# A change to a kernel

A Trainium2 kernel in raw Bass. Each change is traced through the code before it is run; then its result is given, and at the end why.

## The inputs

From the reference program:

~~~python
D_MODEL = 1024
BATCH = 1
SEQ = 256
DEPTH = 1
HEAD_DIM = 64
HEADS_PER_GROUP = 4
ATTN_GROUPS = ((128, 1), (512, 4), (2048, 16))
N_ATTN_HEADS = HEADS_PER_GROUP * len(ATTN_GROUPS)
ATTN_WIDTH = N_ATTN_HEADS * HEAD_DIM
KEYS_PER_QUERY = ATTN_GROUPS[0][0] // ATTN_GROUPS[0][1] + 1
MAX_WINDOW = max(w for w, _ in ATTN_GROUPS)
Q_BLOCK = 128
NEG_INF = -1e30
CONV_CH = 512
CONV_WIDTH = 31
N_BRANCHES = 2
IN_COLS = 2 * CONV_CH + 3 * ATTN_WIDTH + N_BRANCHES * D_MODEL
REL_BUCKETS = 32
REL_MAX_DISTANCE = 2048
PEER_HEADS = 8
PEER_N_KEYS = 128
PEER_N_EXPERTS = PEER_N_KEYS * PEER_N_KEYS
PEER_KEY_DIM = 256
PEER_TOPK = 16
TOKEN_CHUNK = 128
EPS = 1e-6
kernel_name = "hybrid_conv_dilattn_peer_block"
_drawn_inputs = setup_inputs
def setup_inputs(seed: int = 0) -> dict:
    key = jax.random.key(seed)
    ks = jax.random.split(key, 20)
    f32 = jnp.float32
    nrm = lambda k, shape, s: jax.random.normal(k, shape, f32) * s
    L, D = DEPTH, D_MODEL
    return {
        "x": nrm(ks[0], (BATCH, SEQ, D), 1.0),
        "w_in": nrm(ks[1], (L, D, IN_COLS), D ** -0.5),
        "conv_b_glu": nrm(ks[2], (L, 2 * CONV_CH), 0.02),
        "conv_dw_w": nrm(ks[3], (L, CONV_WIDTH, 1, CONV_CH), CONV_WIDTH ** -0.5),
        "conv_dw_b": nrm(ks[4], (L, CONV_CH), 0.02),
        "conv_ln_g": 1.0 + nrm(ks[5], (L, CONV_CH), 0.02),
        "conv_ln_b": nrm(ks[6], (L, CONV_CH), 0.02),
        "conv_w_proj": nrm(ks[7], (L, CONV_CH, D), CONV_CH ** -0.5),
        "conv_b_proj": nrm(ks[8], (L, D), 0.02),
        "q_norm_g": 1.0 + nrm(ks[9], (L, HEAD_DIM), 0.02),
        "k_norm_g": 1.0 + nrm(ks[10], (L, HEAD_DIM), 0.02),
        "rel_bias": nrm(ks[11], (REL_BUCKETS, N_ATTN_HEADS), 0.5),
        "attn_w_proj": nrm(ks[12], (L, ATTN_WIDTH, D), ATTN_WIDTH ** -0.5),
        "mix_w_out": nrm(ks[13], (L, D, D), D ** -0.5),
        "norm1_g": 1.0 + nrm(ks[14], (L, D), 0.02),
        "norm2_g": 1.0 + nrm(ks[15], (L, D), 0.02),
        "peer_w_q": nrm(ks[16], (L, D, PEER_HEADS * PEER_KEY_DIM), D ** -0.5),
        "peer_sub_keys": nrm(ks[17], (L, PEER_HEADS, 2, PEER_N_KEYS, PEER_KEY_DIM // 2), (PEER_KEY_DIM // 2) ** -0.5),
        "peer_u": nrm(ks[18], (L, PEER_N_EXPERTS, D), D ** -0.5),
        "peer_v": nrm(ks[19], (L, PEER_N_EXPERTS, D), 0.5),
    }
def setup_inputs(seed=0):
    import zlib
    import numpy as np
    out = dict(_drawn_inputs(seed))
    spreads = {}
    factors = {'q_norm_g': 5.217, 'k_norm_g': 6.511}
    for name, (base, spread) in spreads.items():
        noise = np.random.default_rng([zlib.crc32(name.encode()), seed]).standard_normal(out[name].shape)
        drawn = base * np.exp(spread * noise) if base else spread * noise
        out[name] = __import__('jax').numpy.asarray(drawn.astype(out[name].dtype))
    for name, factor in factors.items():
        out[name] = (out[name] * factor).astype(out[name].dtype)
    return out
~~~

## The kernel

This version passes the check below. Parts that the changes do not touch are left out, as marked.

~~~python
from contextlib import ExitStack
import numpy as np
import concourse.bass as bass
from concourse import mybir
F32 = mybir.dt.float32
F32R = mybir.dt.float32r
U32 = mybir.dt.uint32
F16 = mybir.dt.float16
ALU = mybir.AluOpType
ACT = mybir.ActivationFunctionType
AX = mybir.AxisListType
P = 128
D = 1024
T = 256
KB = D // P
TC = T // P
CONV_CH, TAPS = 512, 31
CB = CONV_CH // P
HEADS, HD = 12, 64
SLOTS, GROUPS = 4, 3
AW = HEADS * HD
AB = AW // P
WINDOWS = ((128, 1), (512, 4), (2048, 16))
BUCKETS, MAX_DISTANCE = 32, 2048
# ... lines 25 to 29 left out
BW = 384
# ... lines 31 to 34 left out
RING = 4
LEAD = 3
CHUNK_STEPS = PH // 2 + 9
TOP_TILES = 48
EXP_TILE = 52
# ... lines 40 to 63 stand in the diff
            order.append((("v", (n - T_V) // 2) if (n - T_V) % 2 else None, n))
        else:
            order.append((("gate", n - T_GATE), n))
        order += [(("bias", h), None) for h in BIAS_AT.get(n, ())]
        if n == QSS_AT:
# ... lines 69 to 76 stand in the diff
        if n == LNVAR_AT:
            order.append((("lnvar",), None))
    for b in range(AB):
        order += [(("pT", 2 * b), None), (("pT", 2 * b + 1), None)]
        if b:
            order.append((("o", b - 1), None))
# ... lines 83 to 85 left out
    for b in range(KB):
# ... lines 87 to 89 left out
        last = AB * b + AB - 1
# ... lines 91 to 102 left out
BANK_OF = {job: i % 6 if i < _first_pT else (i - _first_pT) % 8 if i < _mix else 4 + (i - _mix + 2) % 4
# ... lines 104 to 112 left out
PAIRS = [(0, 2), (1, 3), (4, 6), (5, 7), (8, 10), (9, 11)]
C_N1, C_N2, C_GLU, C_DW, C_DWB = 0, 8, 16, 24, 24 + CB * TAPS
# ... lines 115 to 119 left out
N_COLS = C_KG + 1
def hybrid_block(nc, x_t, front, cols, rel_bias, onehot, sub_keys, u_tiles, v_tiles, out):
    bias_row = nc.dram_tensor("bias_row", (HEADS, BW), F32, kind="Internal").ap()
    toeplitz = nc.dram_tensor("toeplitz", (HEADS, P * BW), F32, kind="Internal").ap()
    with ExitStack() as ctx:
        def sb(name, shape, dt=F32, stack=ctx):
            return stack.enter_context(nc.sbuf_tensor(name, shape, dt))
        def sem(name):
            return ctx.enter_context(nc.semaphore(name))
        bank = [ctx.enter_context(nc.psum_tensor(f"bank{i}", [P, 512], F32)) for i in range(8)]
        raw = sb("raw", [P, RING, D])
        hi = sb("hi", [P, RING, D], F32R)
        lo = sb("lo", [P, RING, D], F32R)
        nrm = sb("nrm", [P, KB, 2, T], F32R)
        nrm_hi, nrm_lo = nrm[:, :, 0, :], nrm[:, :, 1, :]
# ... lines 135 to 139 left out
        ones = tmp("ones", [P, P])
        prm = tmp("prm", [P, N_COLS])
        relx = tmp("relx", [BUCKETS + 1, HEADS])
        kmask = tmp("kmask", [P, 2 * HEADS - 2])
# ... lines 144 to 146 left out
        sq = tmp("sq", [P, KB, T])
        rs = tmp("rs", [P, 2, 512])
        u_pad = tmp("u_pad", [P, CB, TAPS - 1 + T])
        sig = tmp("sig", [P, CB, T])
        acc = tmp("acc", [P, CB, T])
        qk = tmp("qk", [P, 2 * AB, T])
# ... lines 153 to 156 left out
        pT = tmp("pT", [P, 4, 3, P])
# ... lines 158 to 160 left out
        xg_hi, xg_lo = rounded[:, 0:KB, :], rounded[:, KB:2 * KB, :]
        stat = tmp("stat", [P, 16, TC * HEADS])
        resid = tmp("resid", [P, KB, T])
# ... lines 164 to 181 left out
        S = part(112, 16).rearrange("p (u n) -> p u n", n=NK)
# ... lines 183 to 195 left out
        gate = part(79, 1).rearrange("p (c n) -> p c n", c=TC)
        pickf = part(81, 4).rearrange("p (a t) -> p a t", a=4)
        zs = part(80, 1)[:, 0:3 * TC * PH].rearrange("p (a n) -> p a n", a=3)
        yout = part(0, 8)
        raw_in = [sem(f"raw_in{i}") for i in range(RING)]
        x_in = [sem(f"x_in{i}") for i in range(2)]
# ... lines 202 to 208 stand in the diff
        act_evac, dve_evac = sem("act_evac"), sem("dve_evac")
        const = sem("const")
        squared = sem("squared")
        pair_sums = sem("pair_sums")
        normed = sem("normed")
        nhi, nlo = sem("nhi"), sem("nlo")
        qk_sq = sem("qk_sq")
        gains_ready, rk_ready, rq_ready = sem("gains_ready"), sem("rk_ready"), sem("rq_ready")
        tap = sem("tap")
        score_max, exps, lns, wexp, scaled = sem("score_max"), sem("exps"), sem("lns"), sem("wexp"), sem("scaled")
        o_hi_ready = sem("o_hi_ready")
        centred, centred_sq, ln_out, silu, cu_h, cu_l, biased = [sem(s) for s in (
            "centred", "centred_sq", "ln_out", "silu", "cu_h", "cu_l", "biased")]
        gates_ready = sem("gates_ready")
        merged, m_hi, m_lo = sem("merged"), sem("m_hi"), sem("m_lo")
        chain = sem("chain")
        sc_ready = sem("sc_ready")
        crossed, added, gelu_done = sem("crossed"), sem("added"), sem("gelu_done")
        top_done, gexp, gate_ready, pick_T, pick_ready = [sem(s) for s in (
            "top_done", "gexp", "gate_ready", "pick_T", "pick_ready")]
        second, spread, gate_mm, gated = sem("second"), sem("spread"), sem("gate_mm"), sem("gated")
        blocks_free = sem("blocks_free")
        a_hi, a_lo = sem("a_hi"), sem("a_lo")
        y_began, y_first = sem("y_began"), sem("y_first")
        y_dve, y_act = sem("y_dve"), sem("y_act")
        def wait(eng, s, value):
            if not isinstance(value, int) or value > 0:
                eng.wait_ge(s, value)
        def freed(eng, job):
            wait(eng, dve_evac if freed_by_dve(job) else act_evac, FREED[job])
# ... lines 239 to 250 left out
        def split_hi(act_e, base, it, j):
            s = slot_of(base, j)
            wait_raw(act_e, base, it, j)
            if not (isinstance(it, int) and base + 4 * it + j < RING):
# ... lines 255 to 260 stand in the diff
        def wait_lo(eng, base, it, j):
            eng.wait_ge(lo_ready[slot_of(base, j)], uses(base, it, j))
        def split_lo(eng, base, it, j):
            s = slot_of(base, j)
# ... lines 265 to 270 stand in the diff
                job_done(eng, ("o", (h - 4) // 2))
            copy(pT[:, h % 4, :, :], bank[BANK_OF[("pT", h)]][:, 0:3 * P].rearrange("p (a n) -> p a n", a=3))\
                .then_inc(dve_evac if freed_by_dve(("pT", h)) else act_evac, 1)
        U0, V0 = N_FRONT, N_FRONT + N_U
        S_U, S_V = FRONT_STEPS, FRONT_STEPS + N_U
# ... lines 276 to 282 stand in the diff
                if not (isinstance(it, int) and base + 4 * it + j < RING):
                    wait_lo(sp, base - 4, it, j)
# ... lines 285 to 308 stand in the diff
                    freed(sp, ("score", 11))
                    sp.dma_start(skT, sub_keys).then_inc(sk_in, 16)
            with sp.Fori(0, N_U // RING) as it:
                for j in range(RING):
                    load(u_tiles[it * RING + j], U0, it, j)
            with sp.Fori(0, N_V // RING) as it:
                for j in range(RING):
                    load(v_tiles[it * RING + j], V0, it, j)
            for c in range(TC):
                sp.wait_ge(y_dve, c + 1)
                sp.wait_ge(y_act, c + 1)
                sp.dma_start(out[c], yout[:, c * D:(c + 1) * D]).then_inc(y_out, 16)
            sp.wait_ge(y_out, 16 * TC)
        @block.gpsimd
        def _(pool):
            pool.memset(relx[BUCKETS:BUCKETS + 1, :], NEG).then_inc(const, 1)
            pool.wait_ge(const, 1)
            pool.memset(ones[:, :], 1.0).then_inc(const, 1)
            pool.memset(ident[:, :], 0.0).then_inc(const, 1)
            pool.memset(u_pad[:, :, 0:TAPS - 1], 0.0).then_inc(const, 1)
            pool.memset(kmask[:, :], 0.0).then_inc(const, 1)
            pool.wait_ge(const, 5)
            for r in range(2):
                pool.memset(kmask[r * HD:(r + 1) * HD, HEADS - 2 + r:HEADS - 1 + r], 1.0).then_inc(const, 1)
# ... lines 333 to 337 left out
            def lo_of(g):
                if not by_dve(g, 0):
                    split_lo(pool, g, 0, 0)
# ... lines 341 to 343 left out
            pool.wait_ge(normed, 2 * KB)
            pool.iota(iota_nk[:, :, :], pattern=[[1, NK], [0, PAIR]], base=0, channel_multiplier=0,
                      allow_small_or_imprecise_dtypes=True).then_inc(const, 1)
            for base, tiles in ((U0 + LEAD, HALF), (G_SHARED, N_U + N_V - RING - HALF)):
                with pool.Fori(0, tiles // RING) as it:
                    for j in range(RING):
                        if not by_dve(base, j):
                            split_lo(pool, base, it, j)
        @block.scalar
# ... lines 353 to 378 stand in the diff
                a.wait_ge(score_max, s + 1)
                for h in PAIRS[pair]:
                    pr = p3[:, h, c * P:c * P + w]
                    col = c * HEADS + h
                    a.activation(pr, pr, ACT.Exp, bias=negm[:, col:col + 1],
                                 accum_out=lsum[:, col:col + 1]).then_inc(exps, 1)
            def evac_front(n):
                if n < T_QK:
                    if n % 2 == 0:
                        b = n // 2
                        freed(a, ("glu", n))
                        a.activation(sig[:, b, :], sig[:, b, :], ACT.Sigmoid,
                                     bias=prm[:, C_GLU + CB + b:C_GLU + CB + b + 1]).then_inc(sig_ready, 1)
                elif n < T_V:
# ... lines 393 to 397 left out
                    elif i == 0:
                        a.wait_ge(nhi, KB)
                        a.wait_ge(nlo, KB)
                    a.activation(sq[:, i % KB, :], b, ACT.Square).then_inc(qk_sq, 1)
                    a.copy(qk[:, i, :], b).then_inc(act_evac, 1)
                elif n >= T_GATE:
                    i = n - T_GATE
                    job_done(a, ("gate", i))
                    a.copy(gsig[:, i, :], bank[BANK_OF[("gate", i)]][:, 0:T]).then_inc(act_evac, 1)
                if T_V <= n < T_GATE and (n - T_V) % 2:
                    i = (n - T_V) // 2
                    job_done(a, ("v", i))
                    a.copy(v[:, :, T * i:T * (i + 1)], bank[BANK_OF[("v", i)]][:, :].rearrange(
                        "p (c n) -> p c n", c=TC)).then_inc(act_evac, 1)
                for h in BIAS_AT.get(n, ()):
                    bias_rows(h)
                if n == QSS_AT:
                    job_done(a, ("qss",))
                    a.activation(rq[:, :], bank[BANK_OF[("qss",)]][:, 0:TC * HEADS], ACT.Sqrt, bias=HD * EPS)\
                     .then_inc(act_evac, 1)
                if n == KSS_AT:
                    job_done(a, ("kss",))
# ... lines 420 to 428 stand in the diff
                    exp_of(i)
                if n == WEIGHTS_AT:
                    a.wait_ge(exps, TC * HEADS)
                    a.activation(lnl[:, :], lsum[:, :], ACT.Ln).then_inc(lns, 1)
                if n == WEIGHTS_AT + 1:
                    a.wait_ge(wexp, TC)
                    a.activation(ew[:, :], lse[:, :], ACT.Exp).then_inc(lns, 1)
                if n == LNSUM_AT + 1:
                    job_done(a, ("kss",))
                    a.wait_ge(centred, 1)
                    a.activation(sq[:, 0:CB, :], u_pad[:, :, 0:T], ACT.Square).then_inc(centred_sq, 1)
# ... lines 440 to 448 left out
            def copy_o(b):
                job_done(a, ("o", b))
                a.copy(o_hi[:, b, :], bank[BANK_OF[("o", b)]][:, 0:T]).then_inc(o_hi_ready, 1)
            for b in range(AB):
# ... lines 453 to 457 left out
                if b in (0, 1):
                    for i in (2 * b, 2 * b + 1):
                        a.activation(acc[:, i, :], acc[:, i, :], ACT.Silu, bias=prm[:, C_LNB + i:C_LNB + i + 1],
                                     scale=prm[:, C_LNG + i:C_LNG + i + 1]).then_inc(silu, 1)
                if b == 2:
                    a.wait_ge(silu, CB)
                    a.copy(cu_hi[:, :, :], acc[:, :, :]).then_inc(cu_h, 1)
# ... lines 465 to 468 left out
            for b in range(KB):
# ... lines 470 to 474 left out
                a.copy(nrm_hi[:, b, :], gsig[:, b, :]).then_inc(m_hi, 1)
            for b in range(KB):
                split_hi(a, T_MIX + b + LEAD, 0, 0)
                freed(a, ("mix", b))
                a.activation(sq[:, b, :], resid[:, b, :], ACT.Square).then_inc(squared, 1)
# ... lines 480 to 484 left out
            for u in range(HALVES):
                split_hi(a, T_WQ + u + LEAD, 0, 0)
                job_done(a, ("wq", u))
                a.copy(qT[:, u, :], bank[BANK_OF[("wq", u)]][:, 0:T]).then_inc(act_evac, 1)
# ... lines 489 to 508 left out
            def copy_cross(it, j):
                a.wait_ge(pe_step, it * 4 + (S_U + HALF + j + 1))
                a.wait_ge(gelu_done, it * 4 + (HALF + j - 1))
                a.copy(half_sum[:, j % 2, :], bank[4 + j % 2][:, T:2 * T]).then_inc(crossed, 1)
# ... lines 513 to 516 left out
            def a_split(base_i, it, j):
                wait(a, pe_step, it * 4 + (S_V + base_i + j - 3))
                a.copy(nrm_hi[:, (base_i + j) % RING, :], act[:, it * 4 + (base_i + j), :]).then_inc(a_hi, 1)
# ... lines 520 to 549 left out
            a.copy(yout[:, 512:D], bank[1][:, :]).then_inc(y_act, 1)
            a.wait_ge(pe_step, S_V + N_V)
            a.copy(yout[:, D + 512:2 * D], bank[3][:, :]).then_inc(y_act, 1)
        @block.vector
        def _(dve):
            links = [0]
            def link(ins):
                links[0] += 1
                ins.then_inc(chain, 1)
                dve.wait_ge(chain, links[0])
            def lo_of(g):
                if by_dve(g, 0):
                    split_lo(dve, g, 0, 0)
# ... lines 563 to 591 stand in the diff
            def glu(b):
                u = u_pad[:, b, TAPS - 1:]
                times_rs(2 * b + 1, u)
                freed(dve, ("glu", 2 * b + 1))
                dve.wait_ge(sig_ready, b + 1)
                dve.scalar_tensor_tensor(out=u, in0=u, scalar=prm[:, C_GLU + b:C_GLU + b + 1], in1=sig[:, b, :],
                                         op0=ALU.add, op1=ALU.mult).then_inc(glued, 1)
            def conv_tap(w):
                for b in range(CB):
# ... lines 601 to 603 left out
                    if w == 0:
                        dve.wait_ge(const, 4)
                        dve.wait_ge(glued, b + 1)
                        dve.tensor_scalar(part_sum, src, wt, prm[:, C_DWB + b:C_DWB + b + 1], ALU.mult, ALU.add)\
                           .then_inc(tap, 1)
                    else:
                        dve.wait_ge(tap, CB * (w - 1) + b + 1)
                        dve.scalar_tensor_tensor(out=acc[:, b, :] if w == TAPS - 1 else part_sum, in0=src, scalar=wt,
                                                 in1=part_sum, op0=ALU.mult, op1=ALU.add).then_inc(tap, 1)
            def k_norm(i):
                two = qk[:, AB + 2 * i:AB + 2 * i + 2, :].rearrange("p a t -> p (a t)")
                job_done(dve, ("kb", i))
                if i == 0:
                    dve.wait_ge(gains_ready, 1)
                dve.scalar_tensor_tensor(out=two, in0=two, scalar=gains[:, 0:1], in1=bank[BANK_OF[("kb", i)]][:, :],
                                         op0=ALU.mult, op1=ALU.mult).then_inc(dve_evac, 1)
            def score(s):
                c, pair = divmod(s, len(PAIRS))
# ... lines 622 to 624 left out
                for r, h in enumerate(PAIRS[pair]):
                    col = c * HEADS + h
# ... lines 627 to 635 left out
            def group_weights():
# ... lines 637 to 641 left out
                for c in range(TC):
                    l3 = lse[:, c * HEADS:(c + 1) * HEADS].rearrange("p (g s) -> p g s", g=GROUPS)
                    m3 = gmax[:, c * SLOTS:(c + 1) * SLOTS].unsqueeze(1).broadcast_to([P, GROUPS, SLOTS])
                    dve.tensor_tensor(l3, l3, m3, ALU.subtract).then_inc(wexp, 1)
            def group_factors():
# ... lines 647 to 650 left out
                for c in range(TC):
# ... lines 652 to 654 left out
                    link(dve.tensor_tensor(z3, l3, g3, ALU.mult))
                link(dve.reciprocal(fac[:, :], zz[:, :]))
                link(dve.tensor_tensor(fac[:, :], fac[:, :], ew[:, :], ALU.mult))
            def scale_probs(h):
                for c in range(TC):
                    pr = p3[:, h, c * P:(c + 1) * P + c * P]
# ... lines 661 to 676 stand in the diff
                    dve.wait_ge(const, 8)
                    dve.tensor_copy(ksel[:, :, :].rearrange("p b (r d) -> p b r d", r=2),
                                    ident[0:HEADS, 0:HEADS].rearrange("p (b r) -> p b r", r=2).unsqueeze(3)
                                    .broadcast_to([HEADS, AB, 2, HD])).then_inc(rk_ready, 1)
                if n == QSS_AT + 1:
                    freed(dve, ("qss",))
                    dve.reciprocal(rq[:, :], rq[:, :]).then_inc(rq_ready, 1)
# ... lines 684 to 692 stand in the diff
                for i in SCORES_AT.get(n - 1, ()):
# ... lines 694 to 708 stand in the diff
            def low_o(b):
                dve.wait_ge(o_hi_ready, b + 1)
                dve.tensor_tensor(o_lo[:, b, :], bank[BANK_OF[("o", b)]][:, 0:T], o_hi[:, b, :].bitcast(F32),
                                  ALU.subtract).then_inc(dve_evac, 1)
            freed(dve, ("lnvar",))
            link(dve.reciprocal(rs[:, 0, 0:T], rs[:, 0, 0:T]))
# ... lines 715 to 728 left out
            for b in range(KB):
# ... lines 730 to 733 left out
                dve.scalar_tensor_tensor(out=gsig[:, b, :], in0=bank[BANK_OF[("conv", b)]][:, 0:T],
                                         scalar=prm[:, C_BP + b:C_BP + b + 1], in1=gsig[:, b, :],
                                         op0=ALU.add, op1=ALU.mult).then_inc(dve_evac, 1)
            for b in range(KB):
# ... lines 738 to 741 left out
                dve.tensor_tensor(gsig[:, KB + b, :], bank[BANK_OF[("attn", b)]][:, 0:T], gsig[:, KB + b, :],
                                  ALU.mult).then_inc(dve_evac, 1)
                freed(dve, ("attn", b))
                dve.tensor_tensor(gsig[:, b, :], gsig[:, b, :], gsig[:, KB + b, :], ALU.add).then_inc(merged, 1)
                dve.wait_ge(m_hi, b + 1)
                dve.wait_ge(merged, b + 1)
                dve.tensor_tensor(nrm_lo[:, b, :], gsig[:, b, :], nrm_hi[:, b, :].bitcast(F32), ALU.subtract)\
                   .then_inc(m_lo, 1)
            for b in range(KB):
                lo_of(T_MIX + b + LEAD)
# ... lines 752 to 757 stand in the diff
            normalise(C_N2, 1, range(KB))
            for u in range(HALVES):
                lo_of(T_WQ + u + LEAD)
            dve.wait_ge(const, 9)
            def top16(pair):
# ... lines 763 to 852 left out
            def one_hots(half, it, g):
# ... lines 854 to 866 left out
                two = bass.ds(it * (2 * TOK // PAIR) + g * (TOK // PAIR), TOK // PAIR)
                dve.tensor_tensor(
# ... lines 869 to 871 left out
                    .broadcast_to([P, 2 * TOK // PAIR, HALF, PAIR]), ALU.mult).then_inc(spread, 1)
            def multiply(half, it, g):
                n = it * 2 + (half * GROUPS_N + g)
                wait(dve, gate_mm, n + 1)
# ... lines 876 to 879 left out
            def low_part(base_i, it, j):
                dve.wait_ge(a_hi, it * 4 + (base_i + j + 1))
                s = (base_i + j) % RING
                dve.tensor_tensor(nrm_lo[:, s, :], act[:, it * 4 + (base_i + j), :], nrm_hi[:, s, :].bitcast(F32),
                                  ALU.subtract).then_inc(a_lo, 1)
# ... lines 885 to 930 left out
        def _(pe):
            done = [0]
            def step(ins):
                done[0] += 1
                ins.then_inc(pe_step, 1)
            def start(job):
                before = [other for other in JOBS[:JOBS.index(job)] if BANK_OF[other] == BANK_OF[job]]
                if before:
                    freed(pe, before[-1])
                return bank[BANK_OF[job]]
# ... lines 941 to 951 left out
            def bias_row(h):
                b = start(("bias", h))
                step(pe.matmul(b[0:HEADS, 0:BW], relx[:, :], oneh[:, h, :], start=True, stop=True))
            pe.wait_ge(const, 2)
# ... lines 956 to 980 stand in the diff
                    parts_ready(k)
                    for b, n in zip(banks, tiles):
                        ins = product(b[:, 0:T], n % RING, [(k, k)], nrm_hi, nrm_lo, n, 0, 0,
                                      first=k == 0, last=k == KB - 1)
                        if k == KB - 1:
                            step(ins)
            def norm_ready(round_):
# ... lines 988 to 1002 stand in the diff
                for i in range(AB):
                    ins = pe.matmul(b[0:HEADS, 0:T], kmask[:, HEADS - 2 - 2 * i:2 * HEADS - 2 - 2 * i],
                                    sq[:, (AB + i) % KB, :], start=i == 0, stop=i == AB - 1)
                step(ins)
            def spread_k(i):
                b = start(("kb", i))
                pe.wait_ge(rk_ready, 2)
                for r in range(2):
                    ins = pe.matmul(b[:, r * T:(r + 1) * T], ksel[:, 2 * i + r, :], rk,
                                    start=r == 0, stop=True, skip_group_check=True)
                step(ins)
            def v_tile_of(n):
# ... lines 1015 to 1017 left out
                for m in range(KB // 2):
                    k = r * (KB // 2) + m
                    for c in range(TC):
                        for w_, x_ in ((hi, nrm_hi), (lo, nrm_hi), (hi, nrm_lo)):
                            ins = pe.matmul(b[:, c * T:(c + 1) * T], x_[:, k, c * P:(c + 1) * P],
                                            w_[:, n % RING, 2 * m * P:2 * (m + 1) * P],
# ... lines 1024 to 1044 stand in the diff
                    if n == T_QK:
                        pe.wait_ge(nlo, KB)
                    step(full(n, ("qk", n - T_QK)))
                elif n < T_GATE:
# ... lines 1049 to 1076 stand in the diff
                pe.wait_ge(scaled, 2 * h + 2)
                pe.wait_ge(const, 8)
                for r in range(3):
                    ins = pe.transpose(b[:, r * P:(r + 1) * P], p3[:, h, r * P:(r + 1) * P], ident[:, :])
                step(ins)
            freed(pe, ("v", AB // 2 - 1))
# ... lines 1083 to 1096 stand in the diff
                turn(2 * bl + 1)
                if bl:
                    attend(bl - 1)
            attend(AB - 1)
            pe.wait_ge(cu_l, 1)
# ... lines 1102 to 1106 left out
            for b_ in range(KB):
                b = start(("attn", b_))
                units = list(range(AB * b_, AB * b_ + AB))
                for tile in sorted({u // 8 for u in units}):
                    mine = [u for u in units if u // 8 == tile]
                    n = T_ATT + tile
                    ins = product(b[:, 0:T], n % RING, [(u % 8, u % AB) for u in mine], o_hi, o_lo, n, 0, 0,
                                  first=mine[0] == units[0], last=mine[-1] == units[-1])
                    if mine[-1] == units[-1] or mine[-1] % 8 == 7:
                        step(ins)
            two_tiles([("mix", 0), ("mix", 1)], [T_MIX, T_MIX + 1], lambda k: pe.wait_ge(m_lo, k + 1))
# ... lines 1118 to 1127 stand in the diff
                for k in range(KB):
                    ins = pe.matmul(bank[2 * c + k // 4][:, (k % 4) * P:(k % 4 + 1) * P], resid[:, k, c * P:(c + 1) * P],
                                    ident[:, :], start=k % 4 == 0, stop=False, skip_group_check=True)
            ins.then_inc(y_began, 1)
            two_tiles([("wq", 0), ("wq", 1)], [T_WQ, T_WQ + 1], norm_ready(1))
# ... lines 1133 to 1147 left out
            def u_tile(base_i, it, j):
                wait(pe, gelu_done, it * 4 + (base_i + j - 1))
# ... lines 1150 to 1229 left out
def bucket_rows():
# ... lines 1231 to 1236 left out
    rows = np.zeros((BUCKETS + 1, GROUPS, BW), np.float32)
    for g, (window, dilation) in enumerate(WINDOWS):
        valid = (n >= 0) & (n <= window) & (n % dilation == 0)
        rows[np.where(valid, bucket, BUCKETS), g, np.arange(BW)] = 1.0
    return rows
def kernel(**inputs):
# ... lines 1243 to 1249 left out
    glu = [b for pair in zip(range(CB, 2 * CB), range(CB)) for b in pair]
# ... lines 1251 to 1263 left out
    def col(x):
        return x.reshape(-1, P).T
    cols = np.concatenate([
# ... lines 1267 to 1289 left out
~~~

## The check

Each version is built for the chip and then run in the instruction-level simulator with its race detector on. The run must end, and the outputs must be finite and agree with the reference within bounds. A version can fail by a data race, a semaphore race, a deadlock, NaN or inf, wrong values, a read of memory that it has not written, or a refusal by the build. The simulator fills memory that was never written with NaN and refuses most reads of bytes that still belong to an earlier tile.

## Change 1, to the kernel above

~~~diff
--- before.py
+++ after.py
@@ -40,24 +40,27 @@
 PICK_TILE = 60
 HALF = NK // 2
 GATE_SCALE = 2.0 ** 15
-WARM_UP = 20
+WARM_UP = 19
 G_SHARED = N_FRONT + HALF + LEAD
 TOK = 8
 PAIR = 2
 GROUPS_N = T // TOK
-BIAS_AT = {1: (0, 1, 2)}
-QSS_AT, KSS_AT, KB_AT = 15, 20, 22
-SCORES_AT = {24: (0, 1), 25: (2, 3), 26: (4, 5), 27: (6,), 28: (7,), 29: (8,), 30: (9,), 31: (10,), 32: (11,)}
+BIAS_AT = {4: (0, 1, 2)}
+QSS_AT, KSS_AT, KB_AT = 16, 20, 22
+SCORES_AT = {24: (0, 1), 25: (2, 3), 26: (4, 5), 27: (6, 7), 29: (8, 9), 31: (10, 11)}
 LNSUM_AT, LNVAR_AT = 37, 40
 WEIGHTS_AT = 35
+NORM_AT = {3: (0, 1), 4: (2, 3), 5: (4, 5), 6: (6, 7)}
 TAPS_AT = {}
 for _w in range(TAPS):
     TAPS_AT.setdefault(T_QK + (_w * 4 // 5 if _w < 18 else 14 + _w - 17), []).append(_w)
 def jobs_in_order():
-    order = [(("ssq1",), None)]
+    order = []
     for n in range(T_CONV):
         if n < T_QK:
             order.append((("glu", n), n))
+            if n == 2:
+                order.append((("ssq1",), None))
         elif n < T_V:
             order.append((("qk", n - T_QK), n))
         elif n < T_GATE:
@@ -69,8 +72,8 @@
             order.append((("qss",), None))
         if n == KSS_AT:
             order.append((("kss",), None))
-        if n == KB_AT:
-            order += [(("kb", i), None) for i in range(AB // 2)]
+        if KB_AT <= n < KB_AT + AB // 2:
+            order.append((("kb", n - KB_AT), None))
         order += [(("score", i), None) for i in SCORES_AT.get(n, ())]
         if n == LNSUM_AT:
             order.append((("lnsum",), None))
@@ -202,7 +205,8 @@
         prm_in, rel_in, row_out, bias_out, bias_in, sk_in, y_out = [sem(s) for s in (
             "prm_in", "rel_in", "row_out", "bias_out", "bias_in", "sk_in", "y_out")]
         xhi, xlo = sem("xhi"), sem("xlo")
-        glu_scaled, sig_ready, glued = sem("glu_scaled"), sem("sig_ready"), sem("glued")
+        rs_ready, sig_ready, glued = sem("rs_ready"), sem("sig_ready"), sem("glued")
+        square_run, acc_pairs = sem("square_run"), sem("acc_pairs")
         hi_ready = sem("hi_ready")
         lo_ready = [sem(f"lo_ready{i}") for i in range(RING)]
         pe_step = sem("pe_step")
@@ -255,6 +259,8 @@
                 wait(act_e, pe_step, step_of(base - 4, it, j))
             act_e.copy(hi[:, s, :], raw[:, s, :]).then_inc(hi_ready, 1)
         def by_dve(base, j):
+            if base + j == 1:
+                return True
             if U0 + LEAD <= base + j < G_SHARED:
                 return False
             return slot_of(base, j) == 3 or (base + j >= G_SHARED and slot_of(base, j) == 1)
@@ -265,6 +271,11 @@
             eng.wait_ge(hi_ready, it * 4 + (base + j + 1))
             eng.tensor_tensor(lo[:, s, :], raw[:, s, :], hi[:, s, :].bitcast(F32), ALU.subtract)\
                .then_inc(lo_ready[s], 1)
+        def whole(k, round_):
+            if round_:
+                return sq[:, k, :]
+            i = 1 + k % 3
+            return bank[6 + i // 2][:, (i % 2) * T:(i % 2 + 1) * T]
         def copy_pT(eng, copy, h):
             job_done(eng, ("pT", h))
             if h >= 4:
@@ -276,7 +287,6 @@
         block = ctx.enter_context(nc.Block())
         @block.sync
         def _(sp):
-            sp.dma_start(prm[:, :], cols).then_inc(prm_in, 16)
             for r in range(2):
                 sp.dma_start(resid[:, 4 * r:4 * r + 4, :], x_t[:, 4 * r:4 * r + 4, :]).then_inc(x_in[r], 16)
             def load(src, base, it, j):
@@ -285,24 +295,24 @@
                 sp.dma_start(raw[:, slot_of(base, j), :], src).then_inc(raw_in[slot_of(base, j)], 16)
             for g in range(N_FRONT):
                 load(front[g], g, 0, 0)
-                if g == 1:
+                if g == 5:
                     sp.dma_start(oneh[:, :, :], onehot).then_inc(rel_in, 16)
                     sp.dma_start(relx[0:BUCKETS, :], rel_bias).then_inc(rel_in, 16)
-                if g == 6:
+                if g == 10:
                     freed(sp, ("bias", GROUPS - 1))
                     for i in range(GROUPS):
                         sp.dma_start(bias_row[SLOTS * i:SLOTS * (i + 1), :],
                                      p3[SLOTS * i:SLOTS * (i + 1), i, :]).then_inc(row_out, 16)
-                if g == 9:
+                if g == 13:
                     sp.wait_ge(row_out, 16 * GROUPS)
                     for i in range(GROUPS):
                         h = slice(SLOTS * i, SLOTS * (i + 1))
                         sp.dma_start(toeplitz[h, :].rearrange("h (p w) -> p h w", w=BW),
                                      bias_row[h, :].unsqueeze(0).broadcast_to([P, SLOTS, BW])).then_inc(bias_out, 16)
-                if g == 14:
+                if g == 18:
                     sp.wait_ge(bias_out, 16 * GROUPS)
-                if 14 <= g < 14 + HEADS // 2:
-                    for h in (2 * (g - 14), 2 * (g - 14) + 1):
+                if 18 <= g < 18 + HEADS // 2:
+                    for h in (2 * (g - 18), 2 * (g - 18) + 1):
                         sp.dma_start(bias[:, h, :], toeplitz[h, P - 1:P - 1 + P * (BW - 1)].rearrange(
                             "(p w) -> p w", w=BW - 1)[:, 0:T]).then_inc(bias_in, 16)
                 if g == T_MIX:
@@ -353,26 +363,30 @@
         def _(a):
             def split_norm(k, round_):
                 a.wait_ge(normed, KB * round_ + k + 1)
-                a.copy(nrm_hi[:, k, :], sq[:, k, :]).then_inc(nhi, 1)
+                a.copy(nrm_hi[:, k, :], whole(k, round_)).then_inc(nhi, 1)
             def bias_rows(h):
                 job_done(a, ("bias", h))
                 a.copy(p3[0:HEADS, h, :], bank[BANK_OF[("bias", h)]][0:HEADS, 0:BW]).then_inc(act_evac, 1)
+            a.dma_start(prm[:, :], cols).then_inc(prm_in, 16)
             a.preload_act_table(ACT.Sqrt)
             a.wait_ge(prm_in, 16)
-            for k in range(KB):
-                if k % 4 == 0:
-                    a.wait_ge(x_in[k // 4], 16)
+            a.wait_ge(x_in[0], 16)
+            for k in range(KB // 2):
                 a.activation(xg_hi[:, k, :], resid[:, k, :], ACT.Copy, scale=prm[:, C_N1 + k:C_N1 + k + 1])\
                  .then_inc(xhi, 1)
             split_hi(a, 0, 0, 0)
             split_hi(a, 1, 0, 0)
-            for r in range(2):
-                a.activation(sq[:, 4 * r:4 * r + 4, :], resid[:, 4 * r:4 * r + 4, :], ACT.Square)\
-                 .then_inc(squared, 1)
+            a.activation(sq[:, 0:4, :], resid[:, 0:4, :], ACT.Square).then_inc(squared, 1)
             split_hi(a, 2, 0, 0)
+            a.wait_ge(x_in[1], 16)
+            for i in range(2):
+                a.activation(bank[6 + i][:, :].rearrange("p (k t) -> p k t", t=T), resid[:, 4 + 2 * i:6 + 2 * i, :],
+                             ACT.Square).then_inc(squared, 1)
+            split_hi(a, 3, 0, 0)
             job_done(a, ("ssq1",))
             a.activation(rs[:, 0, 0:T], bank[BANK_OF[("ssq1",)]][:, 0:T], ACT.Sqrt, bias=EPS, scale=1.0 / D)\
              .then_inc(act_evac, 1)
+            a.preload_act_table(ACT.Sigmoid)
             def exp_of(s):
                 c, pair = divmod(s, len(PAIRS))
                 w = P * (c + 1)
@@ -420,9 +434,10 @@
                     a.activation(rk, bank[BANK_OF[("kss",)]][0:HEADS, 0:T], ACT.Sqrt, bias=EPS, scale=1.0 / HD)\
                      .then_inc(act_evac, 1)
             for n in range(T_CONV):
-                split_hi(a, n + LEAD, 0, 0)
-                if n in (2, 3):
-                    for k in range(4 * (n - 2), 4 * (n - 1)):
+                if n > 0:
+                    split_hi(a, n + LEAD, 0, 0)
+                if n in NORM_AT:
+                    for k in NORM_AT[n]:
                         split_norm(k, 0)
                 evac_front(n)
                 for i in SCORES_AT.get(n - 2, ()):
@@ -563,29 +578,47 @@
             def normalise(gain, round_, ks):
                 def lower(k):
                     dve.wait_ge(nhi, KB * round_ + k + 1)
-                    dve.tensor_tensor(nrm_lo[:, k, :], sq[:, k, :], nrm_hi[:, k, :].bitcast(F32), ALU.subtract)\
+                    dve.tensor_tensor(nrm_lo[:, k, :], whole(k, round_), nrm_hi[:, k, :].bitcast(F32), ALU.subtract)\
                        .then_inc(nlo, 1)
+                inv = rs[:, 0, 0:T] if round_ else bank[6][:, 0:T]
                 for k in ks:
-                    dve.scalar_tensor_tensor(out=sq[:, k, :], in0=resid[:, k, :], scalar=prm[:, gain + k:gain + k + 1],
-                                             in1=rs[:, 0, 0:T], op0=ALU.mult, op1=ALU.mult).then_inc(normed, 1)
+                    if round_ == 0:
+                        dve.wait_ge(rs_ready, 2)
+                        wait(dve, nlo, k - 2)
+                    dve.scalar_tensor_tensor(out=whole(k, round_), in0=resid[:, k, :],
+                                             scalar=prm[:, gain + k:gain + k + 1],
+                                             in1=inv, op0=ALU.mult, op1=ALU.mult).then_inc(normed, 1)
                     if k > ks[0]:
                         lower(k - 1)
                 lower(ks[-1])
-            dve.wait_ge(prm_in, 16)
-            for k in range(KB):
+            def x_lo(k):
                 dve.wait_ge(xhi, k + 1)
                 dve.scalar_tensor_tensor(out=xg_lo[:, k, :], in0=resid[:, k, :], scalar=prm[:, C_N1 + k:C_N1 + k + 1],
                                          in1=xg_hi[:, k, :].bitcast(F32), op0=ALU.mult, op1=ALU.subtract)\
                    .then_inc(xlo, 1)
-            for r in range(2):
-                dve.wait_ge(squared, r + 1)
-                dve.tensor_tensor(sq[:, 4 * r:4 * r + 2, :], sq[:, 4 * r:4 * r + 2, :], sq[:, 4 * r + 2:4 * r + 4, :],
-                                  ALU.add).then_inc(pair_sums, 1)
+            dve.wait_ge(prm_in, 16)
+            dve.wait_ge(x_in[0], 16)
+            for k in range(KB // 2):
+                x_lo(k)
+            dve.wait_ge(x_in[1], 16)
+            for k in range(KB // 2, KB):
+                dve.tensor_scalar(xg_hi[:, k, :], resid[:, k, :], prm[:, C_N1 + k:C_N1 + k + 1], None, ALU.mult)\
+                   .then_inc(xhi, 1)
+                x_lo(k)
+            lo_of(1)
+            for i in range(2):
+                part_ = bank[6 + i][:, :].rearrange("p (k t) -> p k t", t=T)
+                dve.wait_ge(squared, 2 + i)
+                dve.tensor_tensor(part_ if i else sq[:, 0:2, :], sq[:, 2 * i:2 * i + 2, :], part_, ALU.add)\
+                   .then_inc(pair_sums, 1)
+            dve.wait_ge(pair_sums, 2)
+            dve.tensor_tensor(sq[:, 0:2, :], sq[:, 0:2, :], part_, ALU.add).then_inc(pair_sums, 1)
             dve.tensor_tensor(gains[:, :], prm[:, C_QG:C_QG + 1], prm[:, C_KG:C_KG + 1], ALU.mult).then_inc(gains_ready, 1)
+            lo_of(3)
             freed(dve, ("ssq1",))
-            link(dve.reciprocal(rs[:, 0, 0:T], rs[:, 0, 0:T]))
-            for g in range(LEAD):
-                lo_of(g)
+            dve.reciprocal(rs[:, 0, 0:T], rs[:, 0, 0:T]).then_inc(rs_ready, 1)
+            dve.wait_ge(rs_ready, 1)
+            dve.tensor_copy(bank[6][:, 0:T], rs[:, 0, 0:T]).then_inc(rs_ready, 1)
             def times_rs(n, to):
                 job_done(dve, ("glu", n))
                 dve.tensor_tensor(to, bank[BANK_OF[("glu", n)]][:, 0:T], rs[:, 0, 0:T], ALU.mult).then_inc(dve_evac, 1)
@@ -661,16 +694,15 @@
                     col = c * HEADS + h
                     dve.tensor_scalar(pr, pr, fac[:, col:col + 1], None, ALU.mult).then_inc(scaled, 1)
             for n in range(T_CONV):
-                lo_of(n + LEAD)
-                if n == 2:
-                    normalise(C_N1, 0, range(KB // 2))
+                if n > 0:
+                    lo_of(n + LEAD)
+                if n in NORM_AT:
+                    normalise(C_N1, 0, NORM_AT[n])
                 if n < T_QK:
                     if n % 2:
                         glu(n // 2)
                     else:
                         times_rs(n, sig[:, n // 2, :])
-                if n == 3:
-                    normalise(C_N1, 0, range(KB // 2, KB))
                 for w_ in TAPS_AT.get(n, ()):
                     conv_tap(w_)
                 if n == 3:
@@ -684,9 +716,8 @@
                 if n == KSS_AT + 1:
                     freed(dve, ("kss",))
                     dve.reciprocal(rk, rk).then_inc(rk_ready, 1)
-                if n == KB_AT + 1:
-                    for i in range(AB // 2):
-                        k_norm(i)
+                if KB_AT < n <= KB_AT + AB // 2:
+                    k_norm(n - KB_AT - 1)
                 if n == min(SCORES_AT) + 1:
                     dve.wait_ge(bias_in, 16 * HEADS)
                     dve.wait_ge(rq_ready, 1)
@@ -694,15 +725,18 @@
                     score(i)
                 if n == WEIGHTS_AT + 1:
                     group_weights()
+                    dve.wait_ge(tap, CB * TAPS)
+                    dve.tensor_tensor(sq[:, CB:CB + 2, :], acc[:, 0:2, :], acc[:, 2:4, :], ALU.add).then_inc(acc_pairs, 1)
                 if n == LNSUM_AT + 1:
                     job_done(dve, ("lnsum",))
-                    dve.wait_ge(tap, CB * TAPS)
                     dve.tensor_scalar(rs[:, 1, 0:T], bank[BANK_OF[("lnsum",)]][:, 0:T], 1.0 / CONV_CH, None, ALU.mult)\
                        .then_inc(dve_evac, 1)
                     freed(dve, ("lnsum",))
                     dve.tensor_tensor(u_pad[:, :, 0:T], acc[:, :, :], rs[:, 1:2, 0:T].broadcast_to([P, CB, T]),
                                       ALU.subtract).then_inc(centred, 1)
                     group_factors()
+                    dve.wait_ge(centred_sq, 1)
+                    dve.tensor_tensor(sq[:, CB:CB + 2, :], sq[:, 0:2, :], sq[:, 2:4, :], ALU.add).then_inc(acc_pairs, 1)
                 if n > LNSUM_AT + 1:
                     for h in range(4 * (n - LNSUM_AT - 2), min(8, 4 * (n - LNSUM_AT - 1))):
                         scale_probs(h)
@@ -752,6 +786,10 @@
                 job_done(dve, ("mix", b))
                 dve.tensor_tensor(resid[:, b, :], bank[BANK_OF[("mix", b)]][:, 0:T], resid[:, b, :], ALU.add)\
                    .then_inc(dve_evac, 1)
+                if b > 1:
+                    dve.wait_ge(squared, 3 + b)
+                    wait(dve, square_run, b - 2)
+                    dve.tensor_tensor(sq[:, 0, :], sq[:, 0, :], sq[:, b - 1, :], ALU.add).then_inc(square_run, 1)
             freed(dve, ("ssq2",))
             dve.wait_ge(dve_evac, FREED[("mix", KB - 1)])
             link(dve.reciprocal(rs[:, 0, 0:T], rs[:, 0, 0:T]))
@@ -956,25 +994,32 @@
             for _ in range(WARM_UP):
                 pe.matmul(bank[5][:, 0:P], ones[:, :], ones[:, :], start=True, stop=True)
             pe.wait_ge(const, 7)
+            def high_products(b, n):
+                pe.wait_ge(hi_ready, n + 1)
+                for k in range(KB):
+                    pe.wait_ge(xlo, k + 1)
+                    for x_ in (xg_hi, xg_lo):
+                        pe.matmul(b[:, 0:T], hi[:, n, k * P:(k + 1) * P], x_[:, k, :],
+                                  start=k == 0 and x_ is xg_hi, stop=False)
+            def low_products(b, n):
+                wait_lo(pe, n, 0, 0)
+                for k in range(KB):
+                    ins = pe.matmul(b[:, 0:T], lo[:, n, k * P:(k + 1) * P], xg_hi[:, k, :],
+                                    start=False, stop=k == KB - 1)
+                step(ins)
             def first_tiles():
-                sums, banks = start(("ssq1",)), [start(("glu", n)) for n in range(2)]
-                for n in range(2):
-                    pe.wait_ge(hi_ready, n + 1)
-                    for k in range(KB):
-                        pe.wait_ge(xlo, k + 1)
-                        for x_ in (xg_hi, xg_lo):
-                            pe.matmul(banks[n][:, 0:T], hi[:, n, k * P:(k + 1) * P], x_[:, k, :],
-                                      start=k == 0 and x_ is xg_hi, stop=False)
-                for k in range(4):
-                    pe.wait_ge(pair_sums, k // 2 + 1)
-                    ins = pe.matmul(sums[:, 0:T], ones[:, :], sq[:, 4 * (k // 2) + k % 2, :], start=k == 0, stop=k == 3)
+                b0, b1, b2 = [start(("glu", n)) for n in range(3)]
+                high_products(b0, 0)
+                high_products(b1, 1)
+                low_products(b0, 0)
+                low_products(b1, 1)
+                high_products(b2, 2)
+                low_products(b2, 2)
+                b = start(("ssq1",))
+                pe.wait_ge(pair_sums, 3)
+                for k in range(2):
+                    ins = pe.matmul(b[:, 0:T], ones[:, :], sq[:, k, :], start=k == 0, stop=k == 1)
                 step(ins)
-                for n in range(2):
-                    wait_lo(pe, n, 0, 0)
-                    for k in range(KB):
-                        ins = pe.matmul(banks[n][:, 0:T], lo[:, n, k * P:(k + 1) * P], xg_hi[:, k, :],
-                                        start=False, stop=k == KB - 1)
-                    step(ins)
             def two_tiles(jobs, tiles, parts_ready):
                 banks = [start(job) for job in jobs]
                 for k in range(KB):
@@ -988,15 +1033,16 @@
                 def wait_k(k):
                     pe.wait_ge(nlo, KB * round_ + k + 1)
                 return wait_k
-            def q_sums():
-                b = start(("qss",))
-                pe.wait_ge(qk_sq, AB)
-                for c in range(TC):
-                    for i in range(AB):
-                        col = c * HEADS + 2 * i
-                        ins = pe.matmul(b[:, col:col + 2], sq[:, i, c * P:(c + 1) * P], kmask[:, HEADS - 2:HEADS],
-                                        start=c == 0 and i == 0, stop=True, skip_group_check=True)
-                step(ins)
+            def q_sums(c):
+                b = start(("qss",)) if c == 0 else bank[BANK_OF[("qss",)]]
+                if c == 0:
+                    pe.wait_ge(qk_sq, AB)
+                for i in range(AB):
+                    col = c * HEADS + 2 * i
+                    ins = pe.matmul(b[:, col:col + 2], sq[:, i, c * P:(c + 1) * P], kmask[:, HEADS - 2:HEADS],
+                                    start=c == 0 and i == 0, stop=True, skip_group_check=True)
+                if c == TC - 1:
+                    step(ins)
             def k_sums():
                 b = start(("kss",))
                 pe.wait_ge(qk_sq, 2 * AB)
@@ -1024,21 +1070,24 @@
                                             start=k == 0 and c == 0 and w_ is hi and x_ is nrm_hi,
                                             stop=k == KB - 1 and x_ is nrm_lo, skip_group_check=True)
                 step(ins)
-            def scores(s):
-                c, pair = divmod(s, len(PAIRS))
+            def scores(two):
+                c = two[0] // len(PAIRS)
                 w = P * (c + 1)
-                b = start(("score", s))
-                freed(pe, ("kb", AB // 2 - 1))
-                for r, h in enumerate(PAIRS[pair]):
-                    rows = slice((h % 2) * HD, (h % 2 + 1) * HD)
-                    ins = pe.matmul(b[:, r * w:(r + 1) * w], qk[rows, h // 2, c * P:(c + 1) * P],
-                                    qk[rows, AB + h // 2, 0:w], start=r == 0, stop=True, skip_group_check=True)
-                step(ins)
+                banks = [start(("score", s)) for s in two]
+                freed(pe, ("kb", two[0] % len(PAIRS) // 2))
+                for r in range(2):
+                    for b, s in zip(banks, two):
+                        h = PAIRS[s % len(PAIRS)][r]
+                        rows = slice((h % 2) * HD, (h % 2 + 1) * HD)
+                        ins = pe.matmul(b[:, r * w:(r + 1) * w], qk[rows, h // 2, c * P:(c + 1) * P],
+                                        qk[rows, AB + h // 2, 0:w], start=r == 0, stop=True, skip_group_check=True)
+                        if r:
+                            step(ins)
             for n in range(T_CONV):
                 if n == 0:
                     first_tiles()
-                elif n == 1:
-                    pe.wait_ge(rel_in, 32)
+                elif n < 3:
+                    pass
                 elif n < T_QK:
                     step(full(n, ("glu", n), xg_hi, xg_lo))
                 elif n < T_V:
@@ -1049,28 +1098,29 @@
                     v_tile_of(n)
                 else:
                     step(full(n, ("gate", n - T_GATE)))
-                for h in BIAS_AT.get(n, ()):
-                    bias_row(h)
-                if n == QSS_AT:
-                    q_sums()
+                if n in BIAS_AT:
+                    pe.wait_ge(rel_in, 32)
+                    for h in BIAS_AT[n]:
+                        bias_row(h)
+                if n in (QSS_AT - 1, QSS_AT):
+                    q_sums(n - QSS_AT + 1)
                 if n == KSS_AT:
                     k_sums()
-                if n == KB_AT:
-                    for i in range(AB // 2):
-                        spread_k(i)
-                for i in SCORES_AT.get(n, ()):
-                    scores(i)
+                if KB_AT <= n < KB_AT + AB // 2:
+                    spread_k(n - KB_AT)
+                if n in SCORES_AT:
+                    scores(SCORES_AT[n])
                 if n == LNSUM_AT:
                     b = start(("lnsum",))
-                    pe.wait_ge(tap, CB * TAPS)
-                    for k in range(CB):
-                        ins = pe.matmul(b[:, 0:T], ones[:, :], acc[:, k, :], start=k == 0, stop=k == CB - 1)
+                    pe.wait_ge(acc_pairs, 1)
+                    for k in range(2):
+                        ins = pe.matmul(b[:, 0:T], ones[:, :], sq[:, CB + k, :], start=k == 0, stop=k == 1)
                     step(ins)
                 if n == LNVAR_AT:
                     b = start(("lnvar",))
-                    pe.wait_ge(centred_sq, 1)
-                    for k in range(CB):
-                        ins = pe.matmul(b[:, 0:T], ones[:, :], sq[:, k, :], start=k == 0, stop=k == CB - 1)
+                    pe.wait_ge(acc_pairs, 2)
+                    for k in range(2):
+                        ins = pe.matmul(b[:, 0:T], ones[:, :], sq[:, CB + k, :], start=k == 0, stop=k == 1)
                     step(ins)
             def turn(h):
                 b = start(("pT", h))
@@ -1083,14 +1133,13 @@
             def attend(bl):
                 b = start(("o", bl))
                 for r in range(2):
-                    h = 2 * bl + r
-                    freed(pe, ("pT", h))
-                    dst = b[r * HD:(r + 1) * HD, 0:T]
-                    vv = [v[:, c, h * HD:(h + 1) * HD] for c in range(TC)]
-                    pe.matmul(dst[:, 0:P], vv[0], pT[:, h % 4, 0, :], start=True, stop=True, skip_group_check=True)
-                    pe.matmul(dst[:, P:T], vv[0], pT[:, h % 4, 1, :], start=True, stop=False, skip_group_check=True)
-                    ins = pe.matmul(dst[:, P:T], vv[1], pT[:, h % 4, 2, :], start=False, stop=True,
-                                    skip_group_check=True)
+                    freed(pe, ("pT", 2 * bl + r))
+                for part_, (c, cols, first, last) in enumerate(((0, slice(0, P), True, True), (0, slice(P, T), True, False),
+                                                                (1, slice(P, T), False, True))):
+                    for r in range(2):
+                        h = 2 * bl + r
+                        ins = pe.matmul(b[r * HD:(r + 1) * HD, cols], v[:, c, h * HD:(h + 1) * HD], pT[:, h % 4, part_, :],
+                                        start=first, stop=last, skip_group_check=True)
                 step(ins)
             for bl in range(AB):
                 turn(2 * bl)
@@ -1118,10 +1167,10 @@
             for b_ in range(2, KB):
                 step(full(T_MIX + b_, ("mix", b_)))
             b = start(("ssq2",))
-            for k in range(KB):
-                pe.wait_ge(squared, 2 + k + 1)
-                ins = pe.matmul(b[:, 0:T], ones[:, :], sq[:, k, :], start=k == 0, stop=k == KB - 1)
-            step(ins)
+            pe.wait_ge(square_run, KB - 2)
+            pe.matmul(b[:, 0:T], ones[:, :], sq[:, 0, :], start=True, stop=False)
+            pe.wait_ge(squared, 3 + KB)
+            step(pe.matmul(b[:, 0:T], ones[:, :], sq[:, KB - 1, :], start=False, stop=True))
             freed(pe, ("attn", KB - 1))
             freed(pe, ("mix", KB - 1))
             for c in range(TC):
~~~

### Trace

1. Hunks in order.
- Constants: WARM_UP 19, BIAS_AT at 4, QSS_AT 16, scores in pairs, NORM_AT; `ssq1` moves behind `glu 2`, and `kb` is spread over n = 22..24.
- Semaphores: `rs_ready`, `square_run` and `acc_pairs` are new; `glu_scaled` goes.
- `by_dve` takes tile 1. `whole` places round-0 normalised blocks in PSUM banks 6 and 7.
- SP: the `prm` load leaves for the scalar queue, and the bias DMAs come four tiles later.
- Scalar: four `xg_hi` blocks instead of eight, squares into banks 6/7, tile 3 split early, `split_norm` reads `whole`.
- Vector: `xg_hi` 4..7, three pair sums, 1/rms copied to bank 6, normalise in pairs, `k_norm` spread, sums of `acc`, squares and `sq` added before the PE.
- PE: new `first_tiles`, `q_sums` in halves, paired scores, two-term lnsum/lnvar, interleaved `attend`, two-term ssq2.

2. Job order against PE steps. JOBS begins glu0, glu1, glu2, ssq1, glu3, glu4, bias0..2, so with `i % 6` the banks are 0, 1, 2, 3, 4, 5, 0, 1, 2. `first_tiles` steps low0, low1, low2, then ssq1, the same order. bias0 waits for glu0's evacuation, which the vector engine does at n=0. Warm-up writes bank 5 on the PE itself. Nothing inverted here.

3. Can the start deadlock? Scalar: xg 0..3, hi0, hi1, square, hi2, squares, hi3, then ssq1. Vector: x_lo 0..3 on xhi 1..4, its own xhi 5..8, `lo_of(1)` on hi_ready 2, sums on squared 2 and 3, `lo_of(3)` on hi_ready 4, then `freed(ssq1)`. PE needs lo 0 and 2 from the Pool, lo 1 from the vector engine, and pair_sums 3. Each wait is met by an earlier instruction of the other engine. No cycle.

4. Is `xhi` a semaphore race, now that two engines raise it? The vector engine raises it only after `dve.wait_ge(xhi, k + 1)` passed with k=3, when all four scalar increments are in. `lo_ready[1]` is also mixed: use 1 by vector, later uses by Pool. Tile 5's split waits hi_ready 6, and the scalar split of tile 5 waits for PE step of tile 1, which followed use 1. Both are ordered.

5. Square sums. squared 1 covers sq[0:4], 2 bank 6, 3 bank 7, each [P,2,256] fp32 = 2048 bytes, one bank. Add 0 reads bank 6 after squared 2; add 1 reads and writes bank 7 after squared 3; the third waits pair_sums 2. Each has one PSUM input, which the engine permits. Sound.

6. Round 2: squared goes on from 3. At b=2 the wait is 5, so squares 0 and 1 are done; b=7 waits 10 and adds sq[6]. That makes six increments, KB-2. PE adds sq[7] after squared 11. The counts meet.

7. qss at n=15/16. q squares use sq slots 0..5; k square i=8 at n=16 overwrites sq[0] while `q_sums(1)` comes after that tile. The branch before `elif i == 0:` is left out, so whether it holds i=8 back cannot be told here; no finding is drawn. Bank: qk8 is index 20 (bank 2), qss 21 (bank 3), whose former user is qk3, so opening it early is safe.

8. Scores. For s=0,1 the heads are 0..3, key blocks 0 and 1, `kb` 0; s=2,3 give kb 1; s=4,5 kb 2; 6,7 return to kb 0. The pairs have one c each, separate banks, and steps in job order. `attend` writes rows 0..63 and 64..127, different quadrants; the second `start` clears bits after columns 0:P are finished. Correct values.

9. acc_pairs. sq[4:6] is written at n=36 after all taps and read for lnsum at n=37; rewritten at n=38 after `job_done(lnsum)` and centred_sq 1. PE waits 2 at n=40. Ordered.

10. `whole(k, 0)`: i = 1 + k%3. k=0 is bank 6 columns 256:512; k=1 bank 7 0:256; k=2 bank 7 256:512; then repeat. Bank 6 columns 0:256 hold the reciprocal. Is a slot reused too soon? k=3 waits nlo 1, so lower(0) and, through nhi, the scalar copy are finished. By bytes it is ordered.

11. By bank? The Trainium skill's PSUM page says ScalarE and VectorE must not access one bank and quadrant at once, disjoint columns and reads against reads included, and that the hardware does not arbitrate. Middle trip, n=5, k=4 and 5. The vector instruction for k=4 writes bank 7 0:256 and raises normed to 5. That releases the scalar `a.copy(nrm_hi[:, k, :], whole(k, round_))`, a read of bank 7. The vector engine next issues k=5: its waits are `rs_ready` 2, met, and `wait(dve, nlo, k - 2)` = 3, met at n=4. It writes bank 7 256:512. The wait on nhi 5 stands only in `lower(4)`, behind that write. Nothing orders scalar read and vector write on bank 7.

12. First trip, n=3: normed 1 releases the scalar read of bank 6 256:512; the vector instruction for k=1 has no nlo wait (1-2 is negative) and reads `inv` in bank 6. Again unordered, reads both. n=4: k=2 is bank 7 while k=3 uses bank 6, so that pair is clean. n=6: k=6 in bank 6, k=7 reads bank 6 again; the same clash as n=3.

13. Could another wait close step 11? Scalar has only normed; vector has rs_ready and nlo. Both successors become ready at the same event, so overlap is the usual schedule. Step 10's ordering covers bytes only.

14. Weighing. Counts, job order, banks of PE jobs and values agree in what is printed. The remaining fault is shared use of banks 6 and 7 by scalar and vector engines, at k=0/1, 4/5 and 6/7, with a write against a read at k=4/5. Since columns are disjoint, a detector that looks at bytes alone would let it through, and then the results would be right. Forecast: a PSUM bank conflict in the first normalisation, with a pass as the main alternative.

Verdict before the run: it fails with a data race (chance of passing: 46 in 100).

### Result

The version failed with a data race.

~~~text
PsumBankConflict: PSUM bank conflict (core 0): Activation READ(bank6) and the earlier DVE READ(bank6) both use PSUM bank 6, partitions 0-31, and nothing orders them: the earlier instruction is DVE instruction #26 and engine Activation is only synchronized with DVE instructions through #25.
Prior Instruction I-1618 : DVE TensorScalarPtr wait:S[rs_ready]>=2 out=[dt.float32@bank7_set:[[512, 128], [1, 256]]] in=[dt.float32@resid_set+256:[[2048, 128], [1, 256]], dt.float32@prm_set+1:[[170, 128], [1, 1]], dt.float32@bank6_set:[[512, 128], [1, 256]]] op0=AluOpType.mult reverse0=False op1=AluOpType.mult reverse1=False apply_transpose=False is_tensor_scalar_addr=False is_scalar_tensor_tensor=True is_tensor_tensor_scan=False negate_second_output=False  update:S[normed]++1
Current Instruction I-535 : ACT TensorCopy wait:S[normed]>=1 out=[dt.float32r@nrm_set:[[4096, 128], [1, 256]]] in=[dt.float32@bank6_set+256:[[512, 128], [1, 256]]]  update:S[nhi]++1
~~~

## Trying a fix

Step 12: I-535 is the scalar read of k=0 in bank 6, I-1618 the k=1 multiply reading `inv` there; `normed` 1 orders only DVE #25. Steps 11 and 12 name the siblings. Alternate blocks between banks 6 and 7, each holding its own 1/rms, and move the reuse wait.

~~~diff
--- before.py
+++ after.py
@@ -275,6 +275,5 @@
             if round_:
                 return sq[:, k, :]
-            i = 1 + k % 3
-            return bank[6 + i // 2][:, (i % 2) * T:(i % 2 + 1) * T]
+            return bank[6 + k % 2][:, T:2 * T]
         def copy_pT(eng, copy, h):
             job_done(eng, ("pT", h))
@@ -581,9 +580,9 @@
                     dve.tensor_tensor(nrm_lo[:, k, :], whole(k, round_), nrm_hi[:, k, :].bitcast(F32), ALU.subtract)\
                        .then_inc(nlo, 1)
-                inv = rs[:, 0, 0:T] if round_ else bank[6][:, 0:T]
                 for k in ks:
+                    inv = rs[:, 0, 0:T] if round_ else bank[6 + k % 2][:, 0:T]
                     if round_ == 0:
-                        dve.wait_ge(rs_ready, 2)
-                        wait(dve, nlo, k - 2)
+                        dve.wait_ge(rs_ready, 3)
+                        wait(dve, nlo, k - 1)
                     dve.scalar_tensor_tensor(out=whole(k, round_), in0=resid[:, k, :],
                                              scalar=prm[:, gain + k:gain + k + 1],
@@ -619,5 +618,6 @@
             dve.reciprocal(rs[:, 0, 0:T], rs[:, 0, 0:T]).then_inc(rs_ready, 1)
             dve.wait_ge(rs_ready, 1)
-            dve.tensor_copy(bank[6][:, 0:T], rs[:, 0, 0:T]).then_inc(rs_ready, 1)
+            for i in range(2):
+                dve.tensor_copy(bank[6 + i][:, 0:T], rs[:, 0, 0:T]).then_inc(rs_ready, 1)
             def times_rs(n, to):
                 job_done(dve, ("glu", n))
~~~

While the scalar engine reads an even block in bank 6, the odd multiply touches only bank 7; while it reads the odd block, `lower` of the even one reads bank 6. The pair ends behind both `nhi` counts. Reuse after two blocks needs `nlo` k-1, raised in the previous pair, so no wait is circular, and `rs_ready` reaches 3. The remaining risk is a later fault, in the left-out lines or the regrouped sums, that the first error hid. Chance of passing: 80 in 100.

The patched version passed the check.

The run confirms that the bank conflict is gone and that nothing else fails the check; the patched version was not run on a chip. The patch cures the fault. It gives up the three-slot rotation for two slots and adds a second copy of the reciprocal, while the blocks and `inv` stay in PSUM. The same lines also part `lower(4)` from the scalar copy of k=5, both formerly in bank 7; no run tested that pair alone.

## Why change 1 failed

The deciding rule, in the message and the Trainium skill's PSUM page: two engines may not use one bank and quadrant unordered, disjoint columns and read against read included. In the kernel before the change, the blocks lay in `sq` and the reciprocal in `rs`, both SBUF, where that rule does not apply.

On a chip the fault can give an error status and wrong values: the page measured `PSUM_COLLISION` and wrong data for overlapping reads (not run here).

The trace in hindsight. Steps 11 and 12 decided it; step 12's n=3 case is the pair in the message. Recounted, the slots in step 10, the `squared` and `square_run` counts in step 6 and the banks in steps 2 and 7 hold.

Step 13 is false in "Both successors become ready at the same event": the k=1 multiply's only wait is `rs_ready` 2, met before `normed` reaches 1; its claim that overlap is usual was a guess. The result settles step 14's doubt: for two engines in PSUM the checker works by bank and partitions, not bytes. Step 11's k=4/5 pair was not the one reported, and the step leaves out a second clash of those blocks: `lower(4)` reads bank 7 while the scalar engine may read k=5 there. Step 4 is too wide in "later uses by Pool": from tile `G_SHARED` on, `by_dve` gives slot 1 back to the vector engine, by a line that the change leaves alone. Step 7 left its sq[0] question on a left-out line; the patched version, which leaves that code alone and passes, answers it for this check.

To carry over. When a change moves intermediates from SBUF into PSUM, check every pair of engines by bank and quadrant, reads against reads and disjoint columns included, and look for a wait before the second engine's next access rather than only before byte reuse.
